# A change to a kernel

A Trainium2 kernel in raw Bass. Each change is traced through the code before it is run; then its result is given, and at the end why.

## The inputs

From the reference program:

~~~python
D_MODEL = 1024
BATCH = 1
SEQ = 1024
DEPTH = 1
N_Q_HEADS = 8
N_KV_HEADS = 2
HEAD_DIM = 64
WINDOW = 128
ATTN_BLOCK = WINDOW
ROPE_THETA = 10000.0
MLSTM_HEADS = 4
MLSTM_HEAD_DIM = 128
MLSTM_CHUNK = 64
CONV_WIDTH = 4
D_FF = -(-8 * D_MODEL // (3 * 256)) * 256
NORM_EPS = 1e-6
ATTN_Q_WIDTH = N_Q_HEADS * HEAD_DIM
ATTN_KV_WIDTH = N_KV_HEADS * HEAD_DIM
MLSTM_WIDTH = MLSTM_HEADS * MLSTM_HEAD_DIM
IN_SPLIT_SIZES = (ATTN_Q_WIDTH, ATTN_KV_WIDTH, ATTN_KV_WIDTH,
                  MLSTM_WIDTH, MLSTM_WIDTH, MLSTM_WIDTH, MLSTM_WIDTH,
                  MLSTM_HEADS, MLSTM_HEADS, D_MODEL, D_MODEL)
IN_WIDTH = sum(IN_SPLIT_SIZES)
RET_HEADS = 8
DSA_HEADS = 8
RET_WIDTH = RET_HEADS * HEAD_DIM
DSA_WIDTH = DSA_HEADS * HEAD_DIM
MIX_WIDTH = RET_WIDTH + DSA_WIDTH
IDX_HEADS = 8
IDX_DIM = 64
TOPK_MAX = 256
RET_CHUNK = 128
Q_BLOCK = 128
D_FF_2 = 2816
CONV_WIDTH_2 = 3
EPS = 1e-6
_drawn_inputs = setup_inputs
def setup_inputs(seed=0):
    out = dict(first_inputs(seed))
    for name, value in second_inputs(seed + 1).items():
        if name != "x":
            out[name + "_2"] = value
    return out
def setup_inputs(seed=0):
    import zlib
    import numpy as np
    out = dict(_drawn_inputs(seed))
    spreads = {}
    factors = {'conv_b': 8.0,
     'attn_sinks': 7.722,
     'mix_norm_post_2': 4.027,
     'ffn_norm_pre_2': 3.753,
     'ffn_norm_post_2': 5.511,
     'conv_b_2': 7.57}
    for name, (base, spread) in spreads.items():
        noise = np.random.default_rng([zlib.crc32(name.encode()), seed]).standard_normal(out[name].shape)
        drawn = base * np.exp(spread * noise) if base else spread * noise
        out[name] = __import__('jax').numpy.asarray(drawn.astype(out[name].dtype))
    for name, factor in factors.items():
        out[name] = (out[name] * factor).astype(out[name].dtype)
    return out
~~~

## The kernel

This version passes the check below. Parts that the changes do not touch are left out, as marked.

~~~python
import numpy as np
from contextlib import ExitStack
import concourse.bass as bass
from concourse import mybir
F32 = mybir.dt.float32
R32 = mybir.dt.float32r
I32 = mybir.dt.int32
ALU = mybir.AluOpType
ACT = mybir.ActivationFunctionType
AX = mybir.AxisListType
P = 128
SEQ = 1024
D = 1024
TB = SEQ // P
KD = D // P
HALF = SEQ // 2
EPS = 1e-6
NEG = -1e30
QH, KVH, HD = 8, 2, 64
# ... lines 20 to 25 left out
RH = 8
OFF_RET, OFF_AQ, OFF_AKV, OFF_IQ, OFF_IK = 0, 2048, 2560, 2688, 3200
W2 = 3272
TOPK = 256
# ... lines 30 to 32 left out
        self.eng, self.sem, self.base, self.k, self.i, self.per = eng, sem, 0, 0, None, 0
# ... lines 34 to 44 left out
        at = self.base + self.k
        self.eng.wait_ge(self.sem, at if self.i is None else self.i * self.per + at)
class Core:
# ... lines 48 to 50 left out
    def sem(self, name):
        self.n += 1
        self.sems.append(self.nc.alloc_semaphore(name=f"{name}_{self.n}"))
        return self.sems[-1]
# ... lines 55 to 58 left out
    def lay(self, kb, name, shape, dt=F32):
        self.n += 1
        return self.nc.alloc_sbuf_tensor_at(f"sb_{name}_{self.n}", shape, dt, offset=self.base + int(kb * 1024))
    def sb(self, scope, name, shape, dt=F32):
        at = self.cursor
        size = int(np.prod(shape[1:])) * (2 if dt == mybir.dt.bfloat16 else 4)
        self.cursor += -(-size // 64) * 64
        scope.callback(setter, self, at)
        self.n += 1
        return self.nc.alloc_sbuf_tensor_at(f"sb_{name}_{self.n}", shape, dt, offset=self.base + at)
def setter(core, at):
    core.cursor = min(core.cursor, at)
# ... lines 71 to 98 left out
        acc_ready, summed, own, x_got = core.sem("acc_ready"), core.sem("summed"), core.sem("own"), core.sem("x_got")
# ... lines 100 to 103 left out
            def _(act):
                angles.sines(act)
                act.wait_ge(x_got, 16 * TB)
                for t in range(TB):
                    nc.scalar.activation(junk[:, :], x_sb[:, t, :], ACT.Square, scale=D ** -0.5, accum_out=ms[:, t:t + 1]).then_inc(squared, 1)
                    act.wait_ge(squared, t + 1)
            @block.sync
            def _(sp):
                for n in range(2 * KD):
                    if n == 8:
                        for t in range(TB):
                            sp.dma_start(x_sb[:, t, :], dr["x"][0, t * P:(t + 1) * P, :]).then_inc(x_got, 16)
                    if n >= 8:
                        sp.wait_ge(wa_used, n - 7)
                    sp.dma_start(wt[:, n % 8, :], wv[:, n % KD, n // KD * D:(n // KD + 1) * D]).then_inc(wa_got[n % 8], 16)
# ... lines 119 to 138 left out
            def _(pe):
                for j in range(2):
                    pe.wait_ge(acc_ready, j + 1)
                    for n in range(KD):
                        last = nc.tensor.matmul(core.ps[:, 0, j * KD + n:j * KD + n + 1],
                                                acc[:, j, n * P:(n + 1) * P], cst["ones"][:, 0:1], start=True, stop=True)
                    last.then_inc(summed, 1)
class LateMod:
    PARTS = 4
    def __init__(self, core, wt, acc, modc, cst, col, hf_gain, post):
        self.core, self.wt, self.acc, self.modc, self.cst, self.col = core, wt, acc, modc, cst, col
# ... lines 150 to 158 left out
    def add_up(self, dve, chain, first, last):
        nc, wt, acc = self.core.nc, self.wt, self.acc
        for n in range(first, last):
# ... lines 162 to 165 left out
            to, tile, c = acc[:, j % 2, :], wt[:, n % 4, :], self.col("c")[:, k:k + 1]
# ... lines 167 to 186 left out
def norm_phase(core, x_sb, h, gain, shift, cst, ms, load=None):
    nc = core.nc
    RING = 4
    with ExitStack() as scope:
        val = core.sb(scope, "values", [P, RING, HALF])
        rs = core.sb(scope, "rs", [P, TB])
        y_ready, hi_done, root = core.sem("y_ready"), core.sem("hi_done"), core.sem("root")
        turned, val_ready, split_done = core.sem("turned"), core.sem("val_ready"), core.sem("split_done")
        loaded = core.sem("loaded")
        with nc.Block() as block:
            @block.sync
            def _(sp):
                if load:
                    sp.dma_start(*load).then_inc(loaded, 16)
                    sp.wait_ge(loaded, 16)
            @block.gpsimd
            def _(pool):
                nc.gpsimd.tensor_scalar(rs[:, :], ms[:, :], EPS, 1.0, ALU.add, ALU.mult).then_inc(root, 1)
                pool.wait_ge(root, 1)
                nc.gpsimd.tensor_tensor(rs[:, :], rs[:, :], cst["minus_half"], ALU.pow).then_inc(root, 1)
                for n in range(2 * KD):
                    pool.wait_ge(val_ready, n + 1)
                    nc.gpsimd.tensor_scalar(h.hi[:, n % KD, n // KD * HALF:(n // KD + 1) * HALF], val[:, n % RING, :], 1.0, 0.0,
                                            ALU.mult, ALU.add).then_inc(hi_done, 1)
            @block.scalar
            def _(act):
                for n in range(2 * KD):
                    k = n % KD
                    act.wait_ge(turned, n + 1)
                    if n >= RING:
                        act.wait_ge(split_done, n - RING + 1)
                    nc.scalar.activation(val[:, n % RING, :], core.ps[:, n % 8, :], ACT.Identity, scale=gain[:, k:k + 1],
                                         bias=shift[:, k:k + 1] if shift is not None else 0.0).then_inc(val_ready, 1)
            @block.vector
            def _(dve):
                dve.wait_ge(root, 2)
                for t in range(TB):
                    nc.vector.tensor_scalar(x_sb[:, t, :], x_sb[:, t, :], rs[:, t:t + 1], None, ALU.mult).then_inc(y_ready, 1)
                for n in range(2 * KD):
                    part = h[:, n % KD, n // KD * HALF:(n // KD + 1) * HALF]
                    dve.wait_ge(val_ready, n + 1)
                    dve.wait_ge(hi_done, n + 1)
                    nc.vector.tensor_tensor(part.lo, val[:, n % RING, :], part.hi.bitcast(F32), ALU.subtract).then_inc(split_done, 1)
                dve.wait_ge(split_done, 2 * KD)
            @block.tensor
            def _(pe):
                for n in range(2 * KD):
                    k, hf = n % KD, n // KD
                    if n >= 8:
                        pe.wait_ge(val_ready, n - 7)
                    for t in range(4):
                        if k == 0:
                            pe.wait_ge(y_ready, hf * 4 + t + 1)
                        last = nc.tensor.transpose(core.ps[:, n % 8, t * P:(t + 1) * P],
                                                   x_sb[:, hf * 4 + t, k * P:(k + 1) * P], cst["ident"])
                    last.then_inc(turned, 1)
# ... lines 243 to 247 left out
        def _(sp):
            for dst, src in loads:
                sp.dma_start(dst, src).then_inc(got, 16)
            sp.wait_ge(got, 16 * len(loads))
        @block.vector
        def _(dve):
            if cst:
                nc.vector.memset(cst["ones"], 1.0).then_inc(set_, 1)
                dve.wait_ge(set_, 1)
class Angles:
    def __init__(self, core, scope, cst, pos, cos, sin, zeros):
        self.nc, self.cst, self.pos, self.cos, self.sin, self.zeros = core.nc, cst, pos, cos, sin, zeros
# ... lines 260 to 293 left out
def rows_phase(core, h, wv, chunks, cos, sin, cst, late=None):
    nc = core.nc
    with ExitStack() as scope:
# ... lines 297 to 303 left out
        hi_done, split_done, k_used = core.sem("hi_done"), core.sem("split_done"), core.sem("k_used")
        gemm_done, dve_read, act_read = core.sem("gemm_done"), core.sem("dve_read"), core.sem("act_read")
        rr_ready, turned, turn_out, own = core.sem("rr_ready"), core.sem("turned"), core.sem("turn_out"), core.sem("own")
# ... lines 307 to 324 left out
        with nc.Block() as block:
# ... lines 326 to 376 left out
            def _(dve):
                chain = Chain(dve, own)
                def split(c):
                    for k in range(KD):
                        dve.wait_ge(hi_done, c * KD + k + 1)
                        nc.vector.tensor_tensor(w.lo[:, k, 0:width[c]], raw[:, k, 0:width[c]],
                                                w.hi[:, k, 0:width[c]].bitcast(F32), ALU.subtract).then_inc(split_done, 1)
# ... lines 384 to 424 left out
            def _(act):
                def split(c):
                    for k in range(KD):
# ... lines 428 to 430 left out
                        nc.scalar.activation(w.hi[:, k, 0:width[c]], raw[:, k, 0:width[c]], ACT.Copy).then_inc(hi_done, 1)
                def out(n):
# ... lines 433 to 439 left out
                    nc.scalar.activation(chunks[c]["out"](t), src, ACT.Copy).then_inc(turn_out, 1)
                split(0)
                for n, (c, t) in enumerate(items):
                    if t == TB - 1 and c + 1 < len(chunks):
                        split(c + 1)
                    for at, wide, dst, func, scale in chunks[c].get("copies", ()):
# ... lines 446 to 448 left out
                        to, src = dst(t), core.ps[:, n % 4, at:at + wide]
                        if len(to.shape) == 3:
                            src = src.rearrange("p (h e) -> p h e", h=to.shape[1])
                        nc.scalar.activation(to, src, func, scale=scale).then_inc(act_read, 1)
# ... lines 453 to 458 left out
def window_phase(core, qT, kT, v, sink, yaT, cst):
    nc = core.nc
    with ExitStack() as scope:
# ... lines 462 to 469 left out
        q_ready, s_done, s_free, neg_ready, exp_done = (core.sem(n) for n in ("q_ready", "s_done", "s_free", "neg_ready", "exp_done"))
        t_done, t_out_act, t_out_dve, pv_done, o_free, o_ready, ot_done, ya_out, own = (core.sem(n) for n in (
            "t_done", "t_out_act", "t_out_dve", "pv_done", "o_free", "o_ready", "ot_done", "ya_out", "own"))
        with nc.Block() as block:
            @block.gpsimd
            def _(pool):
                with pool.Fori(0, TB) as n:
                    pool.wait_ge(s_done, n * 2 + 1)
                    copy(nc, qs[:, :, :], qT[:, :, bass.ds(n * P, P)], cst).then_inc(q_ready, 1)
                    copy(nc, kw[:, :, :], kT[:, :, bass.ds(n * P, 2 * P)], cst).then_inc(q_ready, 1)
            @block.tensor
            def _(pe):
                pe.sem_inc(s_done, 1)
                def scores(n, g):
                    pe.wait_ge(q_ready, n * 2 + 2)
                    pe.wait_ge(s_free, n * 2 + (g + 1))
                    for h in range(4):
                        pair, base = (4 * g + h) // 2, HD * (h % 2)
                        rows = slice(base, base + HD)
# ... lines 489 to 491 left out
                    last.then_inc(s_done, 1)
# ... lines 493 to 524 left out
            def _(dve):
# ... lines 526 to 533 left out
                def maximum(n, g):
                    dve.wait_ge(s_done, n * 2 + (g + 2))
# ... lines 536 to 542 left out
                    nc.vector.tensor_tensor(sd[:, g], sink[:, g], mx[:, g], ALU.subtract).then_inc(neg_ready, 1)
# ... lines 544 to 568 left out
            def _(act):
# ... lines 570 to 577 left out
                def round_(n, more):
                    for g in range(2):
                        act.wait_ge(t_done, n * 2 + (g + 1))
                        nc.scalar.activation(pT[:, g, 0], core.ps[:, 4, :], ACT.Copy).then_inc(t_out_act, 1)
# ... lines 582 to 584 left out
                    nc.scalar.activation(yaT[:, :, bass.ds(n * P, P)], core.ps[:, 6, :].rearrange("p (j q) -> p j q", q=P),
                                         ACT.Copy).then_inc(ya_out, 1)
# ... lines 587 to 594 left out
def gates_phase(core, if_rows, b_i, b_f, cst, lane, R, gcol, dec, v_ones):
    nc = core.nc
    with ExitStack() as scope:
# ... lines 598 to 601 left out
        turned, own, abs_ready, ln_done, rows_ready, exp_done, g_turned, g_out = (core.sem(n) for n in (
            "turned", "own", "abs_ready", "ln_done", "rows_ready", "exp_done", "g_turned", "g_out"))
        chunk = lambda a: a.rearrange("p (n l) -> p n l", l=L)
        each = lambda a: a.unsqueeze(2).to_broadcast([MH, TB, L])
        with nc.Block() as block:
# ... lines 607 to 655 left out
            def _(act):
                act.wait_ge(abs_ready, 1)
                nc.scalar.activation(a_row[:, :], a_row[:, :], ACT.Exp, scale=-1.0).then_inc(g_out, 1)
                act.wait_ge(g_out, 1)
                nc.scalar.activation(a_row[:, :], a_row[:, :], ACT.Ln, bias=1.0).then_inc(ln_done, 1)
                act.wait_ge(rows_ready, 1)
                nc.scalar.activation(lane[LANES[1]:LANES[1] + MH, :], f_row[:, :], ACT.Exp).then_inc(exp_done, 1)
                nc.scalar.activation(lane[LANES[2]:LANES[2] + MH, :], logf[:, :], ACT.Exp).then_inc(exp_done, 1)
                nc.scalar.activation(lane[LANES[3]:LANES[3] + MH, :], a_row[:, :], ACT.Exp).then_inc(exp_done, 1)
                nc.scalar.activation(dec_row[:, :], dec_row[:, :], ACT.Exp).then_inc(exp_done, 1)
def mlstm_phase(core, qmT, kmT, v_rows, R, gcol, dec, h_rows, cst):
    nc = core.nc
    E = MD + 1
    with ExitStack() as scope:
# ... lines 670 to 680 left out
        with nc.Block() as block:
            @block.gpsimd
            def _(pool):
                def stage(n):
                    copy(nc, kc[:, :, :], kmT[:, :, bass.ds(n * L, L)], cst).then_inc(qk_ready, 1)
                    copy(nc, qc[:, :, :], qmT[:, :, bass.ds(n * L, L)], cst).then_inc(qk_ready, 1)
                def round_(n, more):
                    if more:
                        pool.wait_ge(inter_done, n + 1)
                        pool.sem_inc(passed, 1)
                        stage(n + 1)
                stage(0)
                in_chunks(pool, round_)
            @block.tensor
            def _(pe):
# ... lines 696 to 701 left out
                def scores(n):
# ... lines 703 to 706 left out
                    last.then_inc(s_done, 1)
# ... lines 708 to 737 left out
            def _(dve):
# ... lines 739 to 749 left out
                def weighted(n):
                    dve.wait_ge(s_done, n + 1)
# ... lines 752 to 754 left out
                def round_(n, more):
                    dve.wait_ge(state_done, n + 1)
                    for h in range(MH):
                        part = core.ps[:, (7, 2)[h // 2], h % 2 * E:(h % 2 + 1) * E]
                        moved = nc.vector.scalar_tensor_tensor(state[:, h, :], state[:, h, :], dec[:, bass.ds(n + h * TB, 1)],
# ... lines 760 to 781 left out
            def _(act):
                act.sem_inc(inter_out, 1)
                def weights(n):
                    act.wait_ge(w0_ready, n + 2)
                    act.wait_ge(sw_ready, n + 1)
                    for h in range(MH):
                        nc.scalar.activation(w1[:, h], w0[:, h], ACT.Exp, bias=gcol[:, bass.ds(n, 1), 0, h]).then_inc(w_ready, 1)
# ... lines 789 to 807 left out
        own, sums, root, rows_ready, turned, out_done = (core.sem(n) for n in ("own", "sums", "root", "rows_ready", "turned", "out_done"))
# ... lines 809 to 834 left out
            def _(act):
                act.wait_ge(sums, 1)
                nc.scalar.activation(sq[:, :, :], h_rows[:, :, :], ACT.Square).then_inc(root, 1)
                act.wait_ge(sums, 2)
                nc.scalar.activation(var[:, :, :], var[:, :, :], ACT.Sqrt).then_inc(root, 1)
            @block.tensor
            def _(pe):
                pe.wait_ge(rows_ready, 1)
                for n in range(2 * MH):
                    h, hf = n % MH, n // MH
                    for t in range(4):
                        last = nc.tensor.transpose(core.ps[:, n, t * P:(t + 1) * P],
                                                   h_rows[:, hf * 4 + t, h * MD:(h + 1) * MD], cst["ident"])
                    last.then_inc(turned, 1)
def split_tile(nc, pool, passed, hi_done, count, raw, w, done):
    pool.sem_inc(passed, 1)
    nc.gpsimd.tensor_scalar(w.hi, raw, 1.0, 0.0, ALU.mult, ALU.add).then_inc(hi_done, 1)
    pool.wait_ge(hi_done, count)
    nc.gpsimd.tensor_tensor(w.lo, raw, w.hi.bitcast(F32), ALU.subtract).then_inc(done, 1)
def qko_phase(core, h, wv, taps, bias, qkT, soT):
    nc = core.nc
    with ExitStack() as scope:
# ... lines 857 to 860 left out
        mm_done, bank_free, base_done, taps_done, silu_done, own, hi_done, split_done, passed = (core.sem(n) for n in (
            "mm_done", "bank_free", "base_done", "taps_done", "silu_done", "own", "hi_done", "split_done", "passed"))
        ps = lambda j: core.ps[:, 2 * j:2 * j + 2, :].rearrange("p b n -> p (b n)")
        n_qk, n_o = 2 * MH, MH
        with nc.Block() as block:
            @block.sync
            def _(sp):
                for first, tiles, before in ((OFF_MQK, n_qk, 0), (OFF_MO, n_o, n_qk)):
                    with sp.Fori(0, tiles // 2) as i:
                        for j in range(2):
                            sp.wait_ge(split_done, i * 2 + (before + j + 1))
                            sp.dma_start(raw[:, j], wv[:, :, bass.ds(i * 2 * P + (first + j * P), P)]).then_inc(w_got[j], 16)
            @block.gpsimd
            def _(pool):
                pool.sem_inc(split_done, 2)
                with pool.Fori(0, (n_qk + n_o) // 2) as i:
                    for j in range(2):
                        pool.wait_ge(w_got[j], i * 16 + 16)
                        pool.wait_ge(mm_done, i * 2 + (j + 1))
                        split_tile(nc, pool, passed, hi_done, i * 2 + (j + 1), raw[:, j], w[:, j], split_done)
            @block.tensor
            def _(pe):
                pe.sem_inc(mm_done, 2)
                with pe.Fori(0, (n_qk + n_o) // 2) as i:
                    for j in range(2):
                        pe.wait_ge(split_done, i * 2 + (j + 3))
                        pe.wait_ge(bank_free, i * 2 + (j + 1))
                        for hf in range(2):
                            for k in range(KD):
                                last = multiply(nc, core.ps[:, 2 * j + hf, :], w[:, j, k], h[:, k, hf * HALF:(hf + 1) * HALF],
                                                k == 0, k == KD - 1)
                        last.then_inc(mm_done, 1)
            @block.scalar
            def _(act):
                act.sem_inc(bank_free, 2)
                act.sem_inc(silu_done, 2)
                with act.Fori(0, n_qk // 2) as i:
                    for j in range(2):
                        act.wait_ge(mm_done, i * 2 + (j + 3))
                        act.wait_ge(silu_done, i * 2 + (j + 1))
                        nc.scalar.activation(y[:, j], ps(j), ACT.Identity, scale=taps[:, bass.ds(i * 2 + (3 * n_qk + j), 1)],
                                             bias=bias[:, bass.ds(i * 2 + j, 1)]).then_inc(base_done, 1)
# ... lines 903 to 925 left out
def merge_phase(core, h, yaT, ymT, wv, wba, wbm, mT):
    nc = core.nc
    KB = MH
    with ExitStack() as scope:
# ... lines 930 to 935 left out
        mm_done, read, sig_done, own, hi_done, split_done, passed = (core.sem(n) for n in (
# ... lines 937 to 939 left out
            def _(sp):
                with sp.Fori(0, KD // 2) as i:
                    for j in range(2):
                        sp.wait_ge(read, i * 4 + (2 * j + 1))
                        for s, b in enumerate((wba, wbm)):
                            sp.dma_start(wb[:, j, s], b[:, :, bass.ds(i * 2 * P + j * P, P)]).then_inc(b_got[j], 16)
                        for s, off in enumerate((OFF_GA, OFF_GM)):
                            sp.wait_ge(split_done, i * 4 + (2 * j + s + 1))
                            sp.dma_start(raw[:, s], wv[:, :, bass.ds(i * 2 * P + (off + j * P), P)]).then_inc(g_got[s], 16)
            @block.gpsimd
            def _(pool):
                pool.sem_inc(split_done, 2)
                with pool.Fori(0, KD // 2) as i:
                    for j in range(2):
                        for s in range(2):
                            pool.wait_ge(g_got[s], i * 32 + (16 * j + 16))
                            pool.wait_ge(mm_done, i * 4 + (2 * j + 1))
                            split_tile(nc, pool, passed, hi_done, i * 4 + (2 * j + s + 1), raw[:, s], wg[:, 2 * j + s], split_done)
# ... lines 958 to 978 left out
            def _(act):
                with act.Fori(0, KD) as i:
                    for hf in range(2):
                        act.wait_ge(mm_done, i * 2 + (hf + 4))
                        act.wait_ge(read, i * 2 + (hf + 1))
                        nc.scalar.activation(sg[:, hf], core.ps[:, 4 * hf:4 * hf + 2, :], ACT.Sigmoid).then_inc(sig_done, 1)
# ... lines 985 to 996 left out
def up_phase(core, h, wg, wu, actT, conv=None):
    nc = core.nc
    with ExitStack() as scope:
# ... lines 1000 to 1003 left out
        mm_done, read, base_done, taps_done, silu_done, act_done, own, hi_done, split_done, passed = (core.sem(n) for n in (
            "mm_done", "read", "base_done", "taps_done", "silu_done", "act_done", "own", "hi_done", "split_done", "passed"))
        ps = lambda j, s: core.ps[:, 4 * j + 2 * s:4 * j + 2 * s + 2, :].rearrange("p b n -> p (b n)")
        rounds = FT // 2
        with nc.Block() as block:
            @block.sync
            def _(sp):
                with sp.Fori(0, rounds) as i:
                    for j in range(2):
                        for s, src in enumerate((wg, wu)):
                            sp.wait_ge(split_done, i * 4 + (2 * j + s + 1))
                            sp.dma_start(raw[:, s], src[:, :, bass.ds(i * 2 * P + j * P, P)]).then_inc(w_got[s], 16)
            @block.gpsimd
            def _(pool):
                pool.sem_inc(split_done, 2)
                with pool.Fori(0, rounds) as i:
                    for j in range(2):
                        for s in range(2):
                            pool.wait_ge(w_got[s], i * 32 + (16 * j + 16))
                            pool.wait_ge(mm_done, i * 4 + (2 * j + s + 1))
                            split_tile(nc, pool, passed, hi_done, i * 4 + (2 * j + s + 1), raw[:, s], w[:, s], split_done)
# ... lines 1025 to 1038 left out
            def _(act):
                with act.Fori(0, rounds) as i:
                    for j in range(2):
                        act.wait_ge(act_done, i * 2 + (j + 1))
                        if conv:
                            taps, bias = conv
                            for s in range(2):
                                act.wait_ge(mm_done, i * 4 + (2 * j + s + 3))
                                at = lambda row: bass.ds(i * 2 + (row * 2 * FT + s * FT + j), 1)
                                nc.scalar.activation(y[:, j, s], ps(j, s), ACT.Identity, scale=taps[:, at(2)],
                                                     bias=bias[:, at(0)]).then_inc(base_done, 1)
# ... lines 1050 to 1057 left out
            def _(dve):
# ... lines 1059 to 1061 left out
                with dve.Fori(0, rounds) as i:
# ... lines 1063 to 1074 left out
                    for j in range(2):
# ... lines 1076 to 1078 left out
                        up = y[:, j, 1] if conv else ps(j, 1)
# ... lines 1080 to 1086 left out
def out_phase(core, aT, kt, wv, gain, mix, x_dram, out_dram, cst, next_ss=None):
# ... lines 1088 to 1091 left out
    with ExitStack() as scope:
# ... lines 1093 to 1114 left out
        with nc.Block() as block:
# ... lines 1116 to 1133 left out
            def _(pool):
                for g in range(TB // 2):
                    at = slice(2 * g, 2 * g + 2)
                    pool.wait_ge(sq_done, TB + 2 * g + 2)
                    nc.gpsimd.tensor_tensor(rs[:, at].unsqueeze(2), ssq[:, at, 0:1], ssq[:, at, 1:2], ALU.add).then_inc(summed, 1)
                    pool.wait_ge(summed, 2 * g + 1)
                    nc.gpsimd.tensor_scalar(rs[:, at], rs[:, at], EPS, 1.0, ALU.add, ALU.mult).then_inc(summed, 1)
                    pool.wait_ge(summed, 2 * g + 2)
                    nc.gpsimd.tensor_tensor(rs[:, at], rs[:, at], cst["minus_half"][:, 0:2], ALU.pow).then_inc(roots, 1)
# ... lines 1143 to 1169 left out
            def _(dve):
# ... lines 1171 to 1175 left out
                def split(u, k, j, first, last):
                    src = aT[:, k, :] if isinstance(k, int) else aT[:, bass.ds(k, 1), :].rearrange("p a n -> p (a n)")
                    dve.wait_ge(hi_done, u * 2 + 2)
                    nc.vector.tensor_tensor(a.lo[:, j], src, a.hi[:, j].bitcast(F32), ALU.subtract).then_inc(split_done, 1)
                    nc.vector.tensor_tensor(w.lo[:, j], raw[:, j], w.hi[:, j].bitcast(F32), ALU.subtract).then_inc(split_done, 1)
# ... lines 1181 to 1202 left out
            def _(act):
                def split(u, k, j, first, last):
                    src = aT[:, k, :] if isinstance(k, int) else aT[:, bass.ds(k, 1), :].rearrange("p a n -> p (a n)")
                    act.wait_ge(k_done, u + 1)
                    nc.scalar.activation(a.hi[:, j], src, ACT.Copy).then_inc(hi_done, 1)
                    got = u // 2 * 16 + 16 if isinstance(u, int) else (u - j) * 8 + 16
                    act.wait_ge(w_got[j], got)
                    nc.scalar.activation(w.hi[:, j], raw[:, j], ACT.Copy).then_inc(hi_done, 1)
# ... lines 1211 to 1213 left out
                        if half * TB + t:
                            act.wait_ge(sq_done, half * TB + t)
                        nc.scalar.activation(junk[:, 0:W], core.ps[:, t, :], ACT.Square, scale=D ** -0.5,
                                             accum_out=ssq[:, t, half:half + 1]).then_inc(sq_done, 1)
                in_pairs(act, 0, split)
                for j in range(2):
                    split(kt + j, j, j, False, False)
                squares(0)
                with act.Fori(1, pairs) as i:
                    for j in range(2):
                        split(i * 2 + (kt + j), i * 2 + j, j, False, False)
                squares(1)
                if next_ss is not None:
                    for t in range(TB):
                        act.wait_ge(x_done, t + 1)
                        act.wait_ge(sq_done, 2 * TB + t)
                        nc.scalar.activation(junk[:, :], mix[:, t, :], ACT.Square, scale=D ** -0.5,
                                             accum_out=next_ss[:, t:t + 1]).then_inc(sq_done, 1)
                    act.wait_ge(sq_done, 3 * TB)
SPAN = [(t + 1) * P for t in range(TB)]
AT = [sum(SPAN[:t]) for t in range(TB)]
PICKED = range(TOPK // P, TB)
# ... lines 1236 to 1261 stand in the diff
                        act.wait_ge(added, n - 3)
                    src = core.ps[:, 2 * (n % 4):2 * (n % 4) + 2, :].rearrange("p b n -> p (b n)")[:, 0:SPAN[t]]
                    nc.scalar.activation(rel[:, n % 4, 0:SPAN[t]], src, ACT.Relu).then_inc(relu_done, 1)
# ... lines 1265 to 1270 stand in the diff
                for n, (t, h) in enumerate(units):
                    part = bias[:, AT[t]:AT[t] + SPAN[t]]
                    dve.wait_ge(relu_done, n + 1)
                    if h:
                        ins = nc.vector.scalar_tensor_tensor(part, rel[:, n % 4, 0:SPAN[t]], iw[:, t, h:h + 1], part, ALU.mult, ALU.add)
                    else:
                        ins = nc.vector.tensor_scalar(part, rel[:, n % 4, 0:SPAN[t]], iw[:, t, 0:1], None, ALU.mult)
                    ins.then_inc(added, 1)
                    dve.wait_ge(added, n + 1)
                    if h == RH - 1:
                        end = part[:, t * P:SPAN[t]]
                        chain(nc.vector.tensor_tensor(end, end, cst["causal_cap"], ALU.min))
def topk(core, dve, chain, passed, masked, counted, bias, tiles):
    nc = core.nc
    kept, cand, near, pair, sign, cnt, need, took, gt, eq, cum, masks = tiles
    rows = lambda j: bias[:, AT[PICKED[j]]:AT[PICKED[j]] + SPAN[PICKED[j]]]
    span = lambda a, j: a[:, 0:SPAN[PICKED[j]]]
    f = lambda a: a[:, :].bitcast(F32)
    for bits, at_first in ((cand, 1 << 30), (near, 1 << 29), (pair, 3 << 29)):
        chain(nc.vector.memset(bits[:, :], at_first))
    for j in range(NP_):
        chain(nc.vector.tensor_scalar(span(gt, j), rows(j), 0.0, 0.0, ALU.is_ge, ALU.add, accum_out=cnt[:, j:j + 1]))
    chain(nc.vector.tensor_scalar(sign[:, :], cnt[:, :], TOPK - 0.5, None, ALU.is_ge))
    for j in range(NP_):
        other = float(SPAN[PICKED[j]] - TOPK + 0.5)
        chain(nc.vector.tensor_scalar(need[:, j:j + 1], sign[:, j:j + 1], TOPK - 0.5 - other, other, ALU.mult, ALU.add))
    chain(nc.vector.tensor_scalar(sign[:, :], sign[:, :], 2.0, -1.0, ALU.mult, ALU.add))
    for j in range(NP_):
        chain(nc.vector.tensor_scalar(rows(j), rows(j), sign[:, j:j + 1], None, ALU.mult))
    with dve.Fori(0, 31) as i:
        chain.start(i, NP_ - len(SUMMED) + 6)
        for j in SUMMED:
            nc.vector.tensor_scalar(mask_of(masks, j), rows(j), f(cand)[:, j:j + 1], None, ALU.is_ge).then_inc(masked, 1)
        for j in range(NP_):
            if j not in SUMMED:
                chain.note(nc.vector.tensor_scalar(mask_of(masks, j), rows(j), f(cand)[:, j:j + 1], 0.0, ALU.is_ge, ALU.add,
# ... lines 1307 to 1319 left out
        at = need[:, j:j + 1]
        chain(nc.vector.tensor_scalar(span(gt, j), rows(j), at, 0.0, ALU.is_gt, ALU.add, accum_out=cnt[:, j:j + 1]))
# ... lines 1322 to 1327 left out
def topk_phase(core, bias):
    nc = core.nc
    with ExitStack() as scope:
# ... lines 1331 to 1335 left out
        own, passed, masked, counted = (core.sem(n) for n in ("own", "passed", "masked", "counted"))
        cnt = tiles[5]
        with nc.Block() as block:
            @block.vector
            def _(dve):
                topk(core, dve, Chain(dve, own), passed, masked, counted, bias, tiles + [masks])
            @block.scalar
            def _(act):
                with act.Fori(0, 31) as i:
                    for n, j in enumerate(SUMMED):
                        act.wait_ge(masked, i * len(SUMMED) + (n + 1))
                        if n:
                            act.wait_ge(counted, i * len(SUMMED) + n)
                        part = mask_of(masks, j)
                        nc.scalar.activation(junk[:, 0:SPAN[PICKED[j]]], part, ACT.Copy, accum_out=cnt[:, j:j + 1]).then_inc(counted, 1)
def sparse_phase(core, aqT, akT, av, bias, attT, cst):
    nc = core.nc
    with ExitStack() as scope:
# ... lines 1354 to 1359 left out
        (q_ready, s_done, s_free, neg_ready, exp_done, t_done, t_out_act, t_out_dve, pv_done, o_ready, ot_done, at_out,
         passed, own) = (core.sem(n) for n in ("q_ready", "s_done", "s_free", "neg_ready", "exp_done", "t_done", "t_out_act",
# ... lines 1362 to 1374 left out
        with nc.Block() as block:
            @block.gpsimd
            def _(pool):
                for t in range(TB):
                    with pool.Fori(0, R4) as i:
                        pool.wait_ge(s_done, i * 2 + t * RH + 1)
                        copy(nc, qs[:, :], aqT[:, bass.ds(i, 1), t * P:(t + 1) * P].rearrange("p a q -> p (a q)"), cst)\
                          .then_inc(q_ready, 1)
            @block.tensor
            def _(pe):
                pe.sem_inc(s_done, 1)
                def scores(t, i, j):
# ... lines 1387 to 1391 left out
                    rows = slice(HD * j, HD * j + HD)
                    for at in range(0, SPAN[t], HALF):
                        to = min(at + HALF, SPAN[t])
                        last = nc.tensor.matmul(core.ps[:, 2 * j + at // HALF, 0:to - at], qs[rows, :], akT[rows, at:to],
                                                start=True, stop=True)
                    last.then_inc(s_done, 1)
# ... lines 1398 to 1425 left out
            def _(dve):
# ... lines 1427 to 1430 left out
                def maximum(t, i, j):
                    if t == TB:
                        return
                    dve.wait_ge(s_done, num(t, i, j) + 2)
# ... lines 1435 to 1450 left out
                for t in range(TB):
                    in_rounds(dve, t, chain, lambda i, j, tn, i_n: head(t, i, j, tn, i_n), 2)
                    sums = den[:, t % 2]
                    dve.wait_ge(exp_done, (t + 1) * RH)
                    chain(nc.vector.reciprocal(sums, sums))
                    dve.wait_ge(pv_done, (t + 1) * RH)
                    if t:
                        dve.wait_ge(ot_done, t)
                    nc.vector.tensor_tensor(ob[:, :, :], core.ps[:, 6, :].rearrange("p (h e) -> p h e", e=HD),
                                            sums.unsqueeze(2).to_broadcast([P, RH, HD]), ALU.mult).then_inc(o_ready, 1)
# ... lines 1461 to 1488 left out
def retention_phase(core, rqT, rk_rows, rv, o_rows, cst):
    nc = core.nc
    with ExitStack() as scope:
# ... lines 1492 to 1497 left out
        (q_staged, k_staged, v_staged, decayed, k_turned, k_out, s_done, s_out, o_done, o_out, st_done, st_ready,
         own) = (core.sem(n) for n in ("q_staged", "k_staged", "v_staged", "decayed", "k_turned", "k_out", "s_done", "s_out",
# ... lines 1500 to 1502 left out
        with nc.Block() as block:
            @block.gpsimd
            def _(pool):
# ... lines 1506 to 1511 left out
                def round_(n, more):
                    if more:
                        pool.wait_ge(s_done, n + 1)
# ... lines 1515 to 1523 left out
            def _(pe):
# ... lines 1525 to 1530 left out
                def scores(n):
                    pe.wait_ge(q_staged, n + 1)
                    pe.wait_ge(k_out, n + 2)
                    for h in range(RH):
                        rows = slice(HD * (h % 2), HD * (h % 2) + HD)
                        last = nc.tensor.matmul(core.ps[:, h % 2, h // 2 * P:(h // 2 + 1) * P], kc[rows, h // 2, :], qc[rows, h // 2, :],
                                                start=True, stop=True)
                    last.then_inc(s_done, 1)
                def round_(n, more):
# ... lines 1540 to 1542 left out
                    for h in range(RH):
                        rows = slice(HD * (h % 2), HD * (h % 2) + HD)
# ... lines 1545 to 1551 left out
                    for h in range(RH):
                        rows = slice(HD * (h % 2), HD * (h % 2) + HD)
# ... lines 1554 to 1563 left out
            def _(dve):
# ... lines 1565 to 1567 left out
                def decay(n):
                    dve.wait_ge(s_done, n + 1)
# ... lines 1570 to 1584 left out
            def _(act):
                act.sem_inc(o_out, 1)
                act.sem_inc(k_out, 1)
                def keys(n):
                    nc.scalar.activation(kr[:, :], rk_rows[:, bass.ds(n, 1), :].rearrange("p a f -> p (a f)"), ACT.Copy).then_inc(k_staged, 1)
                def values(n):
                    nc.scalar.activation(vc[:, :, :], row(rv, n), ACT.Copy).then_inc(v_staged, 1)
                def turned(n):
                    act.wait_ge(k_turned, n + 1)
                    nc.scalar.activation(kc[:, :, :], core.ps[:, 5, :].rearrange("p (j c) -> p j c", c=P), ACT.Copy).then_inc(k_out, 1)
                def round_(n, more):
                    if more:
                        keys(n + 1)
                        act.wait_ge(s_done, n + 1)
                        turned(n + 1)
                    act.wait_ge(o_done, n + 1)
                    to = row(o_rows, n).rearrange("p (j a) e -> p a j e", a=2)
                    nc.scalar.activation(to, core.ps[:, 2:4, 0:4 * HD].rearrange("p a (j e) -> p a j e", e=HD), ACT.Copy).then_inc(o_out, 1)
# ... lines 1603 to 1609 left out
def ret_norm_phase(core, o_rows, gate, retT, cst):
    nc = core.nc
    with ExitStack() as scope:
        sq = core.sb(scope, "square", [P, TB, RH * HD])
        ms = core.sb(scope, "mean_sq", [P, TB * RH])
        own, sq_done, ms_ready, root, rows_ready, turned, out_done = (core.sem(n) for n in (
            "own", "sq_done", "ms_ready", "root", "rows_ready", "turned", "out_done"))
        heads = lambda a: a.rearrange("p t (h e) -> p (t h) e", e=HD)
        with nc.Block() as block:
            @block.scalar
            def _(act):
                nc.scalar.activation(sq[:, :, :], o_rows[:, :, :], ACT.Square).then_inc(sq_done, 1)
                act.wait_ge(ms_ready, 1)
                nc.scalar.activation(ms[:, :], ms[:, :], ACT.Sqrt).then_inc(root, 1)
                for n in range(0, 8, 2):
                    act.wait_ge(turned, n + 1)
                    nc.scalar.activation(retT[:, n % 4, n // 4 * HALF:(n // 4 + 1) * HALF], core.ps[:, n, :], ACT.Copy).then_inc(out_done, 1)
            @block.vector
            def _(dve):
# ... lines 1629 to 1640 left out
                for n in range(1, 8, 2):
                    dve.wait_ge(turned, n + 1)
                    nc.vector.tensor_copy(retT[:, n % 4, n // 4 * HALF:(n // 4 + 1) * HALF], core.ps[:, n, :]).then_inc(out_done, 1)
                dve.wait_ge(out_done, 8)
            @block.tensor
            def _(pe):
                for n in range(8):
                    j, hf = n % 4, n // 4
                    pe.wait_ge(rows_ready, hf + 1)
                    for t in range(4):
                        last = nc.tensor.transpose(core.ps[:, n, t * P:(t + 1) * P], gate[:, hf * 4 + t, j * P:(j + 1) * P], cst["ident"])
                    last.then_inc(turned, 1)
# ... lines 1653 to 1657 left out
    out, at = {}, 0
# ... lines 1659 to 1662 left out
def block_kernel(nc, dram, out, const_names, ret_names):
# ... lines 1664 to 1667 left out
    H, FREE, X = 7.5, 7.5 + 64, 7.5 + 160
    with ExitStack() as ctx:
        core = Core(nc, dram)
        core.ps = ctx.enter_context(nc.psum_tensor("psum", [P, 8, 512], F32))
        lay = core.lay
        def work_at(kb):
            core.cursor = int(kb * 1024)
# ... lines 1675 to 1683 left out
        cst = {**views(consts, const_names), "ones": ones[:, :]}
# ... lines 1685 to 1687 left out
        rows = lay(X, "rows", [P, TB, D])
# ... lines 1689 to 1726 left out
        out_phase(core, mT, KD, tile_of(dram["w_out"]), post[:, 0], rows, dram["x"], stream[0], cst, squares)
        core.renew_sems()
        actT = lay(FREE, "actT", [P, FT, SEQ])
        work_at(FREE)
        norm_phase(core, rows, h, hf_gain, modc[:, 3 * KD:4 * KD], cst, squares)
        work_at(FREE + 88)
        up_phase(core, h, tile_of(dram["w_ffn_gate"]), tile_of(dram["w_ffn_up"]), actT)
        work_at(H)
        out_phase(core, actT, FT, tile_of(dram["w_ffn_down"]), post[:, 1], rows, stream[0], stream[1], cst, squares)
        core.renew_sems()
        tables = lay(FREE, "tables", [P, wide_of(ret_names)])
        work_at(FREE + 10.5)
        norm_phase(core, rows, h, col("mix_norm_pre_2"), None, cst, squares, (tables[:, :], dram["tables"]))
        tab = views(tables, ret_names)
        cos, sin = (tab[n].rearrange("p (t e) -> p t e", t=TB) for n in ("cos2", "sin2"))
        cst2 = {**cst, **tab}
        rqT = lay(FREE + 10.5, "rqT", [P, 4, SEQ])
        rk_rows, rv, gate = (lay(FREE + 26.5 + 16 * n, name, [P, TB, RH * HD]) for n, name in enumerate(("rk_rows", "rv", "gate")))
        work_at(FREE + 74.5)
        at = lambda n: [(OFF_RET + n * RH * HD, OFF_RET + (n + 1) * RH * HD)]
        rows_phase(core, h, w_in_2, [
            dict(cols=at(0), ropes=[(0, RH, whole)], turned=4, out=lambda t: rqT[:, :, blk(t)]),
            dict(cols=at(1), ropes=[(0, RH, whole)], keep=lambda t: rk_rows[:, t, :]),
            dict(cols=at(2), copies=[(0, RH * HD, lambda t: rv[:, t, :], ACT.Copy, 1.0)]),
            dict(cols=at(3), copies=[(0, RH * HD, lambda t: gate[:, t, :], ACT.Silu, 1.0)]),
        ], cos, sin, cst2)
        o_rows = lay(FREE + 74.5, "o_rows", [P, TB, RH * HD])
        work_at(FREE + 90.5)
        retention_phase(core, rqT, rk_rows, rv, o_rows, cst2)
        mixT = lay(FREE + 10.5, "mixed", [P, KD, SEQ])
        ret_norm_phase(core, o_rows, gate, mixT[:, 0:4, :], cst2)
        iqT, aqT, kiT = lay(FREE + 26.5, "iqT", [P, 4, SEQ]), lay(FREE + 42.5, "aqT", [P, 4, SEQ]), lay(FREE + 58.5, "kiT", [P, 2, SEQ])
        av, iw = lay(FREE + 66.5, "av", [P, TB, HD]), lay(FREE + 68.5, "iw", [P, TB, RH])
        work_at(FREE + 69)
        rows_phase(core, h, w_in_2, [
            dict(cols=[(OFF_IQ, OFF_IK)], ropes=[(0, RH, whole)], turned=4, out=lambda t: iqT[:, :, blk(t)]),
            dict(cols=[(OFF_AKV, OFF_IQ), (OFF_IK, W2)],
                 ropes=[(0, 1, lambda heads: [(0, 0), (0, HD)]), (2 * HD, 1, lambda heads: [(0, 2 * HD), (0, 3 * HD)])],
                 turned=2, out=lambda t: kiT[:, :, blk(t)],
                 copies=[(HD, HD, lambda t: av[:, t, :], ACT.Copy, 1.0), (3 * HD, RH, lambda t: iw[:, t, :], ACT.Copy, TINY)]),
# ... lines 1767 to 1774 stand in the diff
        out_phase(core, mixT, KD, tile_of(dram["w_out_2"]), col("mix_norm_post_2"), rows, stream[1], stream[2], cst, squares)
        core.renew_sems()
        work_at(FREE)
        norm_phase(core, rows, h, col("ffn_norm_pre_2"), None, cst, squares)
        w_up = tile_of(dram["w_up_2"])
        work_at(FREE + 88)
        up_phase(core, h, w_up[:, :, 0:FF], w_up[:, :, FF:2 * FF], actT, (col("conv_w_2"), col("conv_b_2")))
        work_at(H)
        out_phase(core, actT, FT, tile_of(dram["w_down_2"]), col("ffn_norm_post_2"), rows, stream[2], out, cst)
_WEIGHTS = ["w_ada", "w_in", "w_branch_attn", "w_branch_mlstm", "w_out", "w_ffn_gate", "w_ffn_up", "w_ffn_down",
            "w_in_2", "w_out_2", "w_up_2", "w_down_2"]
def shape_constants():
    import numpy as np
    p = np.arange(128)
    rows = p[:, None]
    small = [("ident", np.eye(128)),
             ("minus_half", np.full((128, 8), -0.5)),
             ("band", np.where(p[None, :] > rows, 0.0, -1e30)),
             ("causal", np.where(p[None, :] <= rows, 0.0, -1e30)),
             ("causal_cap", np.where(p[None, :] <= rows, 3.4e38, -3.4e38)),
             ("causal_T", np.where(p[None, :] >= rows, 0.0, -1e30)),
             ("pick", np.repeat(np.eye(128, 4), 128, axis=1)),
# ... lines 1797 to 1833 left out
~~~

## The check

Each version is built for the chip and then run in the instruction-level simulator with its race detector on. The run must end, and the outputs must be finite and agree with the reference within bounds. A version can fail by a data race, a semaphore race, a deadlock, NaN or inf, wrong values, a read of memory that it has not written, or a refusal by the build. The simulator fills memory that was never written with NaN and refuses most reads of bytes that still belong to an earlier tile.

## Change 1, to the kernel above

~~~diff
--- before.py
+++ after.py
@@ -1236,26 +1236,46 @@
 NP_ = len(PICKED)
 SUMMED = tuple(range(NP_ - 3, NP_))
 mask_of = lambda masks, j: masks[:, AT[PICKED[j]] - AT[PICKED[0]]:AT[PICKED[j]] - AT[PICKED[0]] + SPAN[PICKED[j]]]
-def index_phase(core, iqT, ikT, iw, bias, cst):
+def index_phase(core, iqT, ikT, q_parts, iw, bias, cst):
     nc = core.nc
+    PIECES = ((PICKED[0] * P, HALF), (HALF, SEQ))
     with ExitStack() as scope:
         rel = core.sb(scope, "relu", [P, 4, SEQ])
-        s_done, relu_done, added, own = (core.sem(n) for n in ("s_done", "relu_done", "added", "own"))
+        away = core.sb(scope, "q_other_half", [P, RH // 2, SEQ], R32)
+        k_hi, k_lo = core.sb(scope, "k_hi", [P, SEQ], R32), core.sb(scope, "k_lo", [P, SEQ], R32)
+        s_done, relu_done, added, own, hi_done, lo_done, moved = (core.sem(n) for n in (
+            "s_done", "relu_done", "added", "own", "hi_done", "lo_done", "moved"))
         units = [(t, h) for t in PICKED for h in range(RH)]
+        low, up = slice(0, HD), slice(HD, P)
+        even, odd = (q_parts.rearrange("p (j a) n -> p a j n", a=2)[:, a] for a in range(2))
         with nc.Block() as block:
+            @block.sync
+            def _(sp):
+                for n, (a, b) in enumerate(PIECES):
+                    sp.wait_ge(lo_done, 2 * n + 2)
+                    sp.dma_start(even[up, :, a:b], away[low, :, a:b]).then_inc(moved, 16)
+                    sp.wait_ge(lo_done, 2 * n + 3)
+                    sp.dma_start(odd[low, :, a:b], away[up, :, a:b]).then_inc(moved, 16)
             @block.tensor
             def _(pe):
                 for n, (t, h) in enumerate(units):
+                    if h == 0:
+                        pe.wait_ge(moved, 32 if t * P < HALF else 64)
+                        pe.wait_ge(lo_done, 3 if t * P < HALF else 5)
                     if n >= 4:
                         pe.wait_ge(relu_done, n - 3)
-                    rows = slice(HD * (h % 2), HD * (h % 2) + HD)
                     for at in range(0, SPAN[t], HALF):
                         to = min(at + HALF, SPAN[t])
-                        last = nc.tensor.matmul(core.ps[:, 2 * (n % 4) + at // HALF, 0:to - at],
-                                                iqT[rows, h // 2, t * P:(t + 1) * P], ikT[rows, at:to], start=True, stop=True)
+                        for last_part, keys in enumerate((k_hi, k_lo)):
+                            last = nc.tensor.matmul(core.ps[:, 2 * (n % 4) + at // HALF, 0:to - at], q_parts[:, h, t * P:(t + 1) * P],
+                                                    keys[:, at:to], start=not last_part, stop=bool(last_part))
                     last.then_inc(s_done, 1)
             @block.scalar
             def _(act):
+                nc.scalar.activation(k_hi[:, :], ikT, ACT.Copy).then_inc(hi_done, 1)
+                for a, b in PIECES:
+                    nc.scalar.activation(even[low, :, a:b], iqT[low, :, a:b], ACT.Copy).then_inc(hi_done, 1)
+                    nc.scalar.activation(away[up, :, a:b], iqT[up, :, a:b], ACT.Copy).then_inc(hi_done, 1)
                 for n, (t, h) in enumerate(units):
                     act.wait_ge(s_done, n + 1)
                     if n >= 4:
@@ -1265,6 +1285,13 @@
             @block.vector
             def _(dve):
                 chain = Chain(dve, own)
+                dve.wait_ge(hi_done, 1)
+                nc.vector.tensor_tensor(k_lo[:, :], ikT, k_hi[:, :].bitcast(F32), ALU.subtract).then_inc(lo_done, 1)
+                for n, (a, b) in enumerate(PIECES):
+                    dve.wait_ge(hi_done, 2 * n + 2)
+                    nc.vector.tensor_tensor(away[low, :, a:b], iqT[low, :, a:b], even[low, :, a:b].bitcast(F32), ALU.subtract).then_inc(lo_done, 1)
+                    dve.wait_ge(hi_done, 2 * n + 3)
+                    nc.vector.tensor_tensor(odd[up, :, a:b], iqT[up, :, a:b], away[up, :, a:b].bitcast(F32), ALU.subtract).then_inc(lo_done, 1)
                 chain(nc.vector.memset(bias[:, AT[1]:AT[1] + P], 0.0))
                 chain(nc.vector.tensor_copy(bias[:, 0:P], cst["causal"]))
                 chain(nc.vector.tensor_copy(bias[:, AT[1] + P:AT[2]], cst["causal"]))
@@ -1767,8 +1794,10 @@
             dict(cols=[(OFF_AQ, OFF_AKV)], ropes=[(0, RH, whole)], turned=4, out=lambda t: aqT[:, :, blk(t)]),
         ], cos, sin, cst2)
         bias = lay(H, "bias", [P, sum(SPAN)])
+        q_parts = lay(H + 18, "iq_hi_lo", [P, RH, SEQ], R32)
+        work_at(FREE + 69)
+        index_phase(core, iqT, kiT[:, 1, :], q_parts, iw, bias, cst2)
         work_at(H + 18)
-        index_phase(core, iqT, kiT[:, 1, :], iw, bias, cst2)
         topk_phase(core, bias)
         sparse_phase(core, aqT, kiT[:, 0, :], av, bias, mixT[:, 4:8, :], cst2)
         work_at(H)
~~~

### Trace

1. Hunks in order.
- `index_phase` signature: a new operand `q_parts`, and `PIECES = ((256, 512), (512, 1024))`.
- Scratch: `away` [128, 4, 1024] R32, `k_hi` and `k_lo` [128, 1024] R32, beside `rel`. Semaphores `hi_done`, `lo_done` and `moved` are new. `even` and `odd` are views of `q_parts` by head parity.
- New sync program: four DMAs from `away` into `even[up]` and `odd[low]`, 16 on `moved` each.
- Tensor: waits on `moved` and `lo_done` at `h == 0`; two 128-row matmuls per bank in place of one 64-row matmul.
- Scalar: five roundings at the head, `hi_done` 1 to 5.
- Vector: five subtractions at the head, `lo_done` 1 to 5.
- Caller: `q_parts` laid at H + 18, the phase's scratch moved to FREE + 69, then `work_at(H + 18)` for topk.

2. Placement, relative to `core.base`. H = 7.5, FREE = 71.5 and X = 167.5 KiB. `bias` is 4608 * 4 bytes = 18 KiB, at 7.5 to 25.5. `q_parts` is 8 * 1024 * 4 = 32 KiB, at 25.5 to 57.5, below FREE. `iqT` sits at 98 to 114, `aqT` at 114 to 130, `kiT` at 130 to 138, `av` at 138 to 140, and `iw` at 140 to 140.25. No overlap appears among these.

3. Scratch starts at 140.5: `rel` 16, `away` 16, `k_hi` 4, `k_lo` 4, ending at 180.5. That crosses X, where `rows` occupies 167.5 to 199.5. Is `rows` still needed? `norm_phase` has already scaled it in place and turned it into `h`. The next user is `out_phase(core, mixT, ..., rows, stream[1], stream[2], ...)`, which takes it as `mix` and takes the residual from `stream[1]`. The write of `mix` itself is in omitted lines. The printed use of `rows` gives no live content to lose.

4. Does the algebra hold? `ikT` is `kiT[:, 1, :]`. The old code read it at `rows` = 0..63 for even heads and 64..127 for odd, so both halves carry the same key. For h = 0, `even[low]` is the rounded query and `even[up]` receives `away[low]`, which is `iqT[low] - even[low]`. The sum over 128 rows is (hi + lo) dot key. For h = 1, `odd[up]` is `iqT[up] - away[up]` and `odd[low]` receives `away[up]`, the rounded part. This is correct too. `k_hi` and `k_lo` then accumulate with `start=True, stop=False` followed by `start=False, stop=True` in one bank, with no other group opening in between.

5. Semaphore `hi_done`: `k_hi` gives 1, `even` piece 0 gives 2, `away[up]` piece 0 gives 3, and piece 1 gives 4 and 5. The vector program waits 1, then 2 and 3 (n = 0), then 4 and 5 (n = 1). Each wait covers the operand read next.

6. Semaphore `lo_done`: 1 for `k_lo`, 2 and 3 for piece 0, 4 and 5 for piece 1. SP waits 2 before reading `away[low]`, and 3 before reading `away[up]`; 3 follows `hi_done` 3, so the scalar write is covered. For piece 1 the waits are 4 and 5. The tensor program waits 3 for t = 2 and 3 (columns 256 to 511) and 5 for t = 4 to 7, which covers `odd[up]`, `even[low]` and both key tiles.

7. Semaphore `moved`: for t = 2 and 3 the wait is 32. Can piece 1 fill that count? SP issues its third DMA at `lo_done` 4, with no wait on `moved`. All four DMAs can therefore be in flight on one semaphore. The Trainium skill's DMA page states that such a wait can be met by the partial increments of a later DMA. With the first DMA at 10, the second at 16 and the third at 6, the count is 32 while `even[up, :, 256:512]` is incomplete. The wait of 64 covers every increment and is sound. This is a real ordering fault in a built kernel: the value 32 can be reached by different increments.

8. Are the new operands legal for their engines? The scalar Copy into R32 has the form already used for `w.hi`. The vector subtractions take both SBUF inputs from the same start partition: 0 for `low`, 64 for `up`. The matmul operands are both R32, start at partition 0 and span 128 rows; the output is 512 fp32 at most, one bank. Bank 2 * (n % 4) + at // 512 stays in 0 to 7, and `relu_done` n - 3 guards reuse.

9. What dtype do the new DMAs carry? `q_parts = lay(H + 18, "iq_hi_lo", [P, RH, SEQ], R32)`, so `even` and `odd` are float32r. `away` is also R32. The calls are `sp.dma_start(even[up, :, a:b], away[low, :, a:b])` and its `odd` twin, with no bitcast on either side. The dtypes look equal, which suggests a plain copy. The Trainium skill's DMA page (SWDGE vs HWDGE vs iDMA) says otherwise: a float32r source is taken as float32, so a float32r destination is always a cast, and casting belongs to the GpSimd queue alone. It adds that this split is enforced when the kernel is built. These four DMAs are issued from `@block.sync`, the hardware path.

10. Does the printed passing code already contain such a DMA? Its printed loads go into `raw`, `wt`, `x_sb`, `wb` and `tables`. `raw` feeds roundings and appears without a bitcast in the subtractions, where `w.hi` needs `.bitcast(F32)`; `tables` and `x_sb` are F32. R32 tiles such as `w.hi` and `w.lo` are written by engines. No printed line puts a DMA into an R32 tile, so the first `moved` DMA is a new kind of instruction here.

11. The remaining place: `rel` moved from H + 18 to the high scratch, while `topk_phase` starts at H + 18 over `q_parts`, whose last reader is the tensor program of the finished index phase. `mixT[:, 4:8]` still overlays `iqT` only after `iqT` is dead.

12. Ranking. The float32r DMA on the sync queue is certain and arises at build, before any schedule exists. The shared `moved` semaphore at 32 is a second fault that only a kernel past the build could show. Layout and arithmetic hold on the printed lines. The forecast is that the build refuses the first `sp.dma_start` into `even[up]` as a casting DMA on a hardware queue.

Verdict before the run: the build refuses it (chance of passing: 4 in 100).

### Result

The version was refused by the build.

~~~text
ValueError: only gpsimd can initiate dmas that cast (dtypes that differ, or float32r to float32r), but attempted to cast in_=AP(tensor=SBTensorHandle(name='sb_q_other_half_406_9672', shape=VecI64([128, 4, 1024]), dtype=dt.float32r, base_partition=0, manual_sbuf_range=(176768, 193152), manual_base_name='sb_q_other_half_406', donated_from=None), offset=256, ap=[[4096, 64], [1024, 4], [1, 256]], const_val=None, runtime_checks=(), dep_tracking_offset=None) to out=AP(tensor=SBTensorHandle(name='sb_iq_hi_lo_404_9670', shape=VecI64([128, 8, 1024]), dtype=dt.float32r, base_partition=0, manual_sbuf_range=(42624, 75392), manual_base_name='sb_iq_hi_lo_404', donated_from=None), offset=524544, ap=[[8192, 64], [2048, 4], [1, 256]], const_val=None, runtime_checks=(), dep_tracking_offset=None)
  line 1860, in kernel: block_kernel(nc, dram, out, *names)
  line 1799, in block_kernel: index_phase(core, iqT, kiT[:, 1, :], q_parts, iw, bias, cst2)
  line 1252, in index_phase: @block.sync
  line 1256, in _: sp.dma_start(even[up, :, a:b], away[low, :, a:b]).then_inc(moved, 16)
~~~

## Trying a fix

Step 9 found this fault: the message's float32r to float32r cast is the first move from `away`, in at offset 256, to `even[up]` at 524544, issued by `sp`. `pool` may issue all four. Step 7's shared 32 is cured too, by holding piece 1 until `moved` is 32.

~~~diff
--- before.py
+++ after.py
@@ -1250,11 +1250,13 @@
         even, odd = (q_parts.rearrange("p (j a) n -> p a j n", a=2)[:, a] for a in range(2))
         with nc.Block() as block:
-            @block.sync
-            def _(sp):
+            @block.gpsimd
+            def _(pool):
                 for n, (a, b) in enumerate(PIECES):
-                    sp.wait_ge(lo_done, 2 * n + 2)
-                    sp.dma_start(even[up, :, a:b], away[low, :, a:b]).then_inc(moved, 16)
-                    sp.wait_ge(lo_done, 2 * n + 3)
-                    sp.dma_start(odd[low, :, a:b], away[up, :, a:b]).then_inc(moved, 16)
+                    if n:
+                        pool.wait_ge(moved, 32)
+                    pool.wait_ge(lo_done, 2 * n + 2)
+                    pool.dma_start(even[up, :, a:b], away[low, :, a:b]).then_inc(moved, 16)
+                    pool.wait_ge(lo_done, 2 * n + 3)
+                    pool.dma_start(odd[low, :, a:b], away[up, :, a:b]).then_inc(moved, 16)
             @block.tensor
             def _(pe):
~~~

The GpSimd queue may cast, and both operands stay float32r for the matmuls. Piece 1 is issued only after `moved` reaches 32, so 32 means piece 0 and 64 means both; no wait is circular, since no move depends on the tensor program. The remaining risks are the 16 KiB of `rows` territory under the scratch, likely dead, and a rule on such DMAs or on the new matmuls that the build had not yet reached. Chance of passing: 83 in 100.

The patched version passed the check.

The pass confirms the queue rule: `pool` may issue the float32r moves, and the patch cures the refusal; it was not run on a chip. The added wait on `moved` orders piece 1 after piece 0 and gives up their overlap; one semaphore per piece would keep it. No run tested that wait alone. The forecast's "16 KiB of `rows` territory" is 13 KiB, from 167.5 to 180.5; "likely dead" guesses at left-out lines.

## Why change 1 failed

A DMA from float32r to float32r counts as a cast, and only the GpSimd queue may issue one. The builder's message states the rule, and the DMA page of the Trainium skill agrees. Before the change `index_phase` issued no DMA: its matmuls read `iqT` and `ikT` directly at the rows of each head's half, so the rule had nothing to apply to. Moving the four copies to `@block.gpsimd` meets the rule itself.

On a chip. The build refuses this version, so no program exists and nothing reaches a chip.

The trace in hindsight. The forecast was right. Step 9 decided it by reading the R32 tiles on both sides against the queue that issues the copy. Step 10's list of loads is incomplete: it leaves out `sp.dma_start(dst, src)`, whose destinations are not printed, and the types of `wt` and `wb` are not printed either. The forecast does not depend on that list.

The placements agree with the message: the starts of `away` and `q_parts` lie 134144 bytes apart, which is the 131 KiB between 25.5 and 156.5.

Step 7 named a second fault, the wait of 32 on a `moved` shared by four DMAs. The refused build never tested it. The patched version does not have it: the increments of piece 1 are ordered after those that the wait of 32 counts, and such a wait is then safe.

Step 3 rested on left-out lines for how `out_phase` writes `mix`, and step 10 inferred the type of `raw` from its use. The patched version keeps the layout.

To carry over. When a change adds a DMA, check the declared dtype of both ends against the issuing queue: a copy between different dtypes is a cast, float32r to float32r counts as one although the two dtypes match, and only gpsimd may issue a DMA that casts.
